# A change to a kernel

A Trainium2 kernel in raw Bass. Each change is traced through the code before it is run; then its result is given, and at the end why.

## The inputs

From the reference program:

~~~python
D_MODEL = 1024
BATCH = 1
SEQ = 1024
DEPTH = 1
DEC_BATCH = 1
DEC_SEQ = 1024
PAST_LEN = 128
D_MIX = D_MODEL
HEAD_DIM = 64
N_Q_HEADS = 8
N_KV_HEADS = 2
D_ATT = N_Q_HEADS * HEAD_DIM
D_KV = N_KV_HEADS * HEAD_DIM
D_LRU = D_MIX - D_ATT
N_LRU_BLOCKS = 8
LRU_BLOCK = D_LRU // N_LRU_BLOCKS
CONV_W = 4
CONV_PAD_LEFT = 2
LRU_C = 8.0
D_IN = D_ATT + 2 * D_KV + 2 * D_LRU
SPLITS = (D_ATT, D_ATT + D_KV, D_ATT + 2 * D_KV, D_ATT + 2 * D_KV + D_LRU)
GRID_W = 64
ROPE_THETA = 10000.0
ROPE_FREQS = HEAD_DIM // 4
Q_BLOCK = 128
N_EXPERTS = 64
TOP_K = 6
N_GROUPS = 8
TOPK_GROUPS = 4
D_EXPERT = 256
D_SHARED = 256
ROUTED_SCALE = 2.5
MOE_BLOCK = 128
N_MOD = 6
EPS = 1e-6
DN_ALPHA = (2.0 * DEPTH) ** 0.25
DN_BETA = (8.0 * DEPTH) ** -0.25
kernel_name = 'hybrid_rglru_gqa_moe_encoder'
~~~

The reference program's inputs, by name, type and shape:

~~~text
x_prompt: float32 [1, 1024, 1024]
x_sample: float32 [1, 1024, 1024]
c_prompt: float32 [1, 1024]
c_sample: float32 [1, 1024]
w_ada: float32 [1, 1024, 6144]
b_ada: float32 [1, 6144]
w_in: float32 [1, 1024, 1792]
q_norm_g: float32 [1, 64]
k_norm_g: float32 [1, 64]
conv_w: float32 [1, 4, 512]
conv_b: float32 [1, 512]
lru_wa: float32 [1, 2, 8, 64, 64]
lru_ba: float32 [1, 2, 512]
lru_wx: float32 [1, 2, 8, 64, 64]
lru_bx: float32 [1, 2, 512]
lru_lambda: float32 [1, 2, 512]
attn_out_g: float32 [1, 512]
lru_out_g: float32 [1, 512]
w_out: float32 [1, 1024, 1024]
ln1_g: float32 [1, 1024]
ln1_b: float32 [1, 1024]
w_router: float32 [1, 1024, 64]
router_bias: float32 [1, 64]
w_exp_in: float32 [1, 64, 1024, 512]
w_exp_out: float32 [1, 64, 256, 1024]
w_sh_in: float32 [1, 1024, 512]
w_sh_out: float32 [1, 256, 1024]
ln2_g: float32 [1, 1024]
ln2_b: float32 [1, 1024]
~~~

## The kernel

This version passes the check below. Parts that the changes do not touch are left out, as marked.

~~~python
from contextlib import ExitStack
import numpy as np
import concourse.bass as bass
from concourse import mybir
F32 = mybir.dt.float32
I32 = mybir.dt.int32
U32 = mybir.dt.uint32
ALU = mybir.AluOpType
ACT = mybir.ActivationFunctionType
AX = mybir.AxisListType
P = 128
D = 1024
KD = D // P
NB = 2
SEQ = 1024
T = NB * SEQ
NT = T // P
HD = 64
NQ = 8
NKV = 2
# ... lines 21 to 24 left out
KL = D_LRU // P
# ... lines 26 to 28 left out
EPS = 1e-6
# ... lines 30 to 32 left out
N_EXP = 64
# ... lines 34 to 36 left out
D_E = 256
ROUTED_SCALE = 2.5
GRID_W = 64
RING = 4
# ... lines 41 to 45 left out
    def __init__(self, eng, sem, trip=0, per=0, base=0):
        self.eng, self.sem, self.trip, self.per, self.base, self.n = eng, sem, trip, per, base, 0
# ... lines 48 to 53 left out
def front(nc, a, keep, hr, qx, cst, mod_d, lru_d, list_d, acc_d, u2_d, apart):
# ... lines 55 to 62 left out
    with ExitStack() as ctx:
        sb = lambda n, s, d=F32: ctx.enter_context(nc.sbuf_tensor("fr_" + n, s, d))
        ps = lambda n, s: ctx.enter_context(nc.psum_tensor("fr_" + n, s, F32))
        sem = lambda n: used.append(nc.alloc_semaphore("fr_" + n)) or used[-1]
        wq = sb("wq", [P, KD, D_QKV])
        wf = sb("wf", [P, 4, KD, P])
        uT = sb("uT", [P, KD, SEQ])
# ... lines 70 to 89 left out
        st = sb("stats", [P, 2, 2, 6])
# ... lines 91 to 160 left out
        def _(sp):
# ... lines 162 to 169 left out
            def features(n):
# ... lines 171 to 175 left out
                sp.dma_start(wf[:, n % 4, :, :], a["w_in"][:, col:col + P].rearrange("(k p) f -> p k f", p=P)).then_inc(wf_in[n % 4], 16)
# ... lines 177 to 180 left out
            def second(n):
# ... lines 182 to 184 left out
                sp.dma_start(w2[:, n % 6, :], a["w_ada"][k * P:(k + 1) * P, W2 + q * D:W2 + (q + 1) * D]).then_inc(w2_in[n % 6], 16)
# ... lines 186 to 196 left out
            for s in range(NB * SLOTS):
# ... lines 198 to 208 left out
                if s == 12:
                    sp.wait_ge(p2_mm, 32)
                    sp.dma_start(wq[:], a["w_in"][:, 0:D_QKV].rearrange("(k p) f -> p k f", p=P)).then_inc(wq_in, 16)
                    sp.dma_start(gain[:], a["qk_gain"].partition_broadcast(P)).then_inc(tab_in, 16)
                    sp.wait_ge(mod2_ready, 16)
                    for j in range(4):
                        sp.dma_start(mod_d[:, W2:].rearrange("b (q j f) -> j b q f", q=4, j=4)[j], mod2[32 * j:32 * j + NB, :, :]).then_inc(mod2_out, 16)
# ... lines 216 to 224 left out
        def _(pool):
# ... lines 226 to 246 left out
            nc.gpsimd.iota(fill[:, :, 0:1], [[0, 4], [1, P], [0, 1]], base=T, channel_multiplier=0).then_inc(fills, 1)
# ... lines 248 to 277 left out
        def _(act):
            def turn(g, k):
                u = turn_use[g, k]
                b, h = divmod(g, 2)
                act.wait_ge(pt_mm, u + 1)
                if g >= 2:
                    act.wait_ge(kv_mm, 4 * (h + 1))
                nc.scalar.activation(uT[:, k, h * 512:(h + 1) * 512], pT[:, u % 2, :], ACT.Identity, bias=modc[:, k, b:b + 1],
                                     scale=modc[:, KD + k, b:b + 1]).then_inc(pt_copied, 1)
            def feature(s):
# ... lines 288 to 290 left out
                if branch == 0:
                    if n:
                        act.wait_ge(xc_ready, n)
                    dst = xl[:, 2 + h * 512:2 + (h + 1) * 512]
                else:
                    if n >= 2:
                        act.wait_ge(lru_out[n % 2], 16 * (n // 2))
                    dst = gl[:, n % 2, h * 512:(h + 1) * 512]
                nc.scalar.activation(dst, pF[:, u % 2, :], ACT.Copy).then_inc(feat_copied, 1)
# ... lines 300 to 356 left out
            nc.scalar.activation(sc[:], c_[:], ACT.Silu).then_inc(silu_done, 1)
            nc.scalar.activation(sc32[:, :, 0:NB], c_[:], ACT.Silu).then_inc(silu_done, 1)
# ... lines 359 to 389 left out
        def _(dve):
# ... lines 391 to 410 left out
            def stats(n):
                x = x_of(n)
                dve.wait_ge(x_in[n % 8], 16 * (n // 8 + 1))
                for c in range(2):
                    i = nc.vector.bn_stats(st[:, n % 2, c, :], x[:, c * 512:(c + 1) * 512])
                step(i)
                passed(dve, apart)
                step(nc.vector.bn_aggr(mv[:, n % 4, :], st[:, n % 2, :, :].rearrange("p a s -> p (a s)")))
                nc.vector.tensor_scalar(ve[:, n % 4:n % 4 + 1], mv[:, n % 4, 1:2], EPS, None, ALU.add).then_inc(var_ready, 1)
# ... lines 420 to 423 left out
            def modulation():
# ... lines 425 to 428 left out
                for j in range(4):
                    m = slice(4 * j, 4 * j + 4)
                    nc.vector.scalar_tensor_tensor(modc[:, m, :], acc[:, j, :, 0:NB], float(j // 2),
                                                   bcol[:, m].unsqueeze(2).to_broadcast([P, 4, NB]), ALU.add, ALU.add).then_inc(modc_ready, 1)
# ... lines 433 to 537 left out
        def _(pe):
            def turn(g, k):
                u = turn_use[g, k]
                if k == 0:
                    pe.wait_ge(xn_ready, 4 * (g + 1))
                if u >= 2:
                    pe.wait_ge(pt_copied, u - 1)
                for j in range(4):
                    t = nc.tensor.transpose(pT[:, u % 2, j * P:(j + 1) * P], x_of(4 * g + j)[:, k * P:(k + 1) * P], ident)
                t.then_inc(pt_mm, 1)
                if k == KD - 1:
                    pe.wait_ge(pt_mm, u + 1)
                    pe.sem_inc(x_done, 1)
# ... lines 551 to 646 left out
def attention(nc, hr, mod_d, lru_d, w_out, chan_gain, qx, keep, lruT, shared, apart):
    qT, kT, v = keep
    wo, cg, cst, grow, mrow, rms = shared
    GQ = NQ // NKV
    KT = SEQ // P
# ... lines 652 to 654 left out
    with ExitStack() as ctx:
        sb = lambda n, s, d=F32: ctx.enter_context(nc.sbuf_tensor(n, s, d))
        ps = lambda n, s: ctx.enter_context(nc.psum_tensor(n, s, F32))
        sem = lambda n: used.append(nc.alloc_semaphore("at_" + n)) or used[-1]
# ... lines 659 to 675 left out
        pB = ps("at_pB", [P, 512])
        SS = 2 * P
        wo_in, gain_in, wo_folded, mods_in, once = (sem("wo_in"), sem("gain_in"), sem("wo_folded"), sem("mods_in"),
# ... lines 679 to 706 left out
        def _(sp):
# ... lines 708 to 710 left out
            for b in range(NB):
                sp.dma_start(lruT[:, :, b * SEQ:(b + 1) * SEQ], lru_d[:, b * SEQ:(b + 1) * SEQ].rearrange("(c p) t -> p c t", p=P)).then_inc(lru_in[b], 16)
# ... lines 713 to 730 left out
        def _(act):
# ... lines 732 to 737 left out
            def copy_0(n):
# ... lines 739 to 743 left out
                nc.scalar.activation(pT[:, m % 2, 0:KT // 2, at, :], pX[:, 0, :].rearrange("p (k q) -> p k q", q=P), ACT.Copy).then_inc(t0_copied, 1)
            exps(0)
            for n in range(END):
# ... lines 747 to 751 left out
                if m is not None:
# ... lines 753 to 755 left out
                    nc.scalar.activation(RR[:], pB[:, 0:2 * P].rearrange("p (i q) -> p i q", q=P), ACT.Copy).then_inc(rr_copied, 1)
                t = recurrence_tile(n, 0)
                if t is not None:
                    if t % KT == 0:
                        act.wait_ge(lru_in[t // KT], 16)
                    if t:
                        act.wait_ge(lsum_ready, t)
                    nc.scalar.activation(lsq[:], lruT[:, :, t * P:(t + 1) * P], ACT.Square).then_inc(lsq_ready, 1)
# ... lines 764 to 770 left out
        def _(dve):
# ... lines 772 to 776 left out
            def copy_1(n):
# ... lines 778 to 782 left out
                nc.vector.tensor_copy(pT[:, m % 2, KT // 2:KT, at, :], pX[:, 1, :].rearrange("p (k q) -> p k q", q=P)).then_inc(t1_copied, 1)
            def row_sums(m):
                dve.wait_ge(exp_ready, GQ * m + GQ)
# ... lines 786 to 789 left out
                nc.vector.tensor_copy(rrb[:], rr[:, at:at + GQ].rearrange("p (i g) -> p i g", g=NKV).unsqueeze(3).to_broadcast([P, 2, NKV, HD])).then_inc(rrb_ready, 1)
# ... lines 791 to 795 left out
            def fold(c):
                w, i = 1 - c // GQ, c % GQ
                if c == 0:
                    dve.wait_ge(gain_in, 16)
                    dve.wait_ge(wo_in, 16)
                    dve.wait_ge(mods_in, 16 * (1 + 2 * NB))
                nc.vector.scalar_tensor_tensor(wo[:, w, i, :], wo[:, w, i, :], cg[:, w, i:i + 1], grow[:], ALU.mult, ALU.mult).then_inc(wo_folded, 1)
            maxs(0)
            for n in range(END):
# ... lines 805 to 830 left out
                if t is not None and t < NB:
                    nc.vector.tensor_scalar(mrow[:, t, 1, :], mrow[:, t, 1, :], 1.0, None, ALU.add).then_inc(wo_folded, 1)
            dve.wait_ge(ssa_mm, NT)
            dve.wait_ge(ssl_mm, NT)
            nc.vector.tensor_scalar(var[:], pB[:, SS:SS + 2 * NT], ALPHA ** 2 / D_LRU, ALPHA ** 2 * EPS, ALU.mult, ALU.add).then_inc(var_ready, 1)
            dve.wait_ge(wo_folded, 2 * GQ + NB)
        @block.tensor
        def _(pe):
            ident, ones = cst[:, 0, :], cst[:, 2, :]
            def scores(n):
                t = n // NQ
                if n % NQ == 0 and t >= 2:
                    pe.wait_ge(q_in[t % 2], t // 2 * 32)
                if n >= 2:
                    pe.wait_ge(exp_ready, n - 1)
                i, g, b = n % NQ // 2, n % 2, t // KT
                for h in range(2):
                    rows = slice(h * HD, (h + 1) * HD)
                    q = qT[rows, i, t * P:(t + 1) * P] if h == g else qx[rows, t % 2, i, :]
                    m = nc.tensor.matmul(pS[:, n % 2, h * 512:(h + 1) * 512], q, kT[rows, b, g, :], start=True, stop=True)
                m.then_inc(s_mm, 1)
            def transposes(n):
                pe.wait_ge(exp_ready, n + 1)
                for h, (done, copied) in enumerate(((t0_mm, t0_copied), (t1_mm, t1_copied))):
# ... lines 855 to 858 left out
                    m.then_inc(done, 1)
            def values(m, part):
                if part == 0:
                    pe.wait_ge(t0_copied, GQ * (m + 1))
                    pe.wait_ge(t1_copied, GQ * (m + 1))
# ... lines 864 to 873 left out
            def row_sums(m):
# ... lines 875 to 877 left out
                for i in range(2):
                    r = nc.tensor.transpose(pB[:, i * P:(i + 1) * P], rrb[:, i, :, :].rearrange("p g d -> p (g d)"), ident)
                r.then_inc(rr_mm, 1)
            def square_sum(col, src, ready, t, done, copies):
# ... lines 882 to 884 left out
                nc.tensor.matmul(pB[:, SS + col + t:SS + col + t + 1], src[:], ones[:, 0:1], start=True, stop=True).then_inc(done, 1)
            scores(0)
            scores(1)
            for n in range(END):
                if n < HEADS:
                    transposes(n)
                if n + 2 < HEADS:
                    scores(n + 2)
                if 0 <= n // GQ - 1 < GROUPS:
                    values(n // GQ - 1, n % GQ)
                m = is_group(n, 5)
                if m is not None:
                    row_sums(m)
                t = recurrence_tile(n, 4)
                if t is not None:
                    square_sum(NT, lsum, lsum_ready, t, ssl_mm, turned(n))
                t = is_tile(n, 16)
                if t is not None:
# ... lines 903 to 905 left out
def experts(nc, ctx, u2_d, acc_d, count_d, block_d, left, weights, cst, places_left, banks, signals, apart):
    FH = 2 * D_E
    FC = D_E // P
    Q = D // 4
    S = 32
    wi, wo, g2, xg, raw, gidx, w_in, gathered, raw_in = left
    w_exp_in, w_exp_out = weights
    ident = cst[:, 0, :]
    wsi, wso, sl, hg, hT = places_left
    pL, pA, pY, pH, pG = banks
    tables_out, z_stored, z_ready = signals
    sem = lambda n: ctx.enter_context(nc.semaphore("ex_" + n))
    sidx = ctx.enter_context(nc.sbuf_tensor("ex_sidx", [P, 2], I32))
    piece = lambda flat, k, n=1: flat[:, k * 2 * P:(k + n) * 2 * P]
    xT = piece(wsi, 0, 8).rearrange("p (u k t) -> p u k t", u=2, k=KD)
    G, tokf = piece(wsi, 8, 4), piece(wsi, 12).rearrange("p (c t) -> p c t", c=2)
    tok, wgt, second = piece(wsi, 13).bitcast(I32), piece(wsi, 14), piece(wsi, 15)
    y = piece(wso, 8, 8).rearrange("p (u d) -> p u d", u=2)
    spread = piece(wso, 0, 4).rearrange("p (c g a j) -> p c g a j", c=2, g=4, a=4)
    quarter = piece(wso, 4, 4).bitcast(I32).rearrange("p (b g) -> p b g", g=4)
# ... lines 926 to 931 left out
    x_turned, h_mm, silu_ready, h_ready, g_mm, g_copied, y_mm, y_ready = (
        sem("x_turned"), sem("h_mm"), sem("silu_ready"), sem("h_ready"), sem("g_mm"), sem("g_copied"), sem("y_mm"), sem("y_ready"))
    MAXB = N_EXP + T * TOP_K // P
    def pairs(eng):
        return (eng.value_load(count_d[:, RING + N_EXP:RING + N_EXP + 1], min_val=N_EXP, max_val=MAXB) + 1) // 2
    def sync_part(sp):
        sp.sem_inc(w_in[RING - 1], 32)
        def load(r, src_in, src_out):
            sp.dma_start(wi[:, r, :, :], src_in).then_inc(w_in[r], 16)
            sp.dma_start(wo[:, r, :, :], src_out).then_inc(w_in[r], 16)
        for r in range(RING):
            if r:
                load(r, w_exp_in[r].rearrange("(k p) f -> p k f", p=P), w_exp_out[r].rearrange("(c p) d -> p c d", p=P))
                sp.wait_ge(w_in[r - 1], 32)
            sp.sem_inc(w_ready, 1)
        with sp.Fori(1, N_EXP // RING) as q:
            for r in range(RING):
                done = sp.value_load(count_d[:, bass.ds(q * RING + (r + 1), 1)], min_val=0, max_val=MAXB)
                sp.wait_ge(y_mm, done + 1)
                load(r, w_exp_in[bass.ds(q * RING + r, 1)].rearrange("a (k p) f -> p (a k) f", p=P),
                     w_exp_out[bass.ds(q * RING + r, 1)].rearrange("a (c p) d -> p (a c) d", p=P))
                sp.wait_ge(w_in[(r - 1) % RING], q * 32 + 32)
                sp.sem_inc(w_ready, 1)
        sp.wait_ge(w_in[RING - 1], (N_EXP // RING + 1) * 32)
# ... lines 956 to 996 left out
    def scalar_part(act):
        def silu(b):
            act.wait_ge(h_mm, b + 2)
            if not isinstance(b, int):
                act.wait_ge(h_ready, b)
            nc.scalar.activation(sl[:], pH[:, 0:D_E], ACT.Silu).then_inc(silu_ready, 1)
        act.wait_ge(entries_mm, 1)
        nc.scalar.activation(wgt, pA[:, 1, 0:2 * P], ACT.Copy).then_inc(entries_ready, 1)
# ... lines 1005 to 1021 left out
    def vector_part(dve):
        def turn(b, u):
            dve.wait_ge(gathered[u], (b - u) * 32 + 64)
            dve.wait_ge(h_mm, b)
            nc.vector.transpose(xT[:, u, :, :].rearrange("p k (g j) -> p g k j", g=4), xg[:, u, :, :].rearrange("p g (k i) -> p g k i", i=S)).then_inc(x_turned, 1)
        def gate(b):
            dve.wait_ge(silu_ready, b + 1)
            nc.vector.tensor_tensor(hg[:], sl[:], pH[:, D_E:FH], ALU.mult).then_inc(h_ready, 1)
        for c in range(2):
            dve.wait_ge(spread_mm, c + 1)
            nc.vector.tensor_copy(quarter[:, c * P:(c + 1) * P, :].rearrange("p b g -> p g b"), pL[:, c, :].rearrange("p (g b) -> p g b", g=4)).then_inc(quarter_ready, 1)
        turn(0, 0)
        dve.wait_ge(entries_mm, 2)
        nc.vector.tensor_scalar(second, pA[:, 0, 0:2 * P], float(SEQ) - 0.5, None, ALU.is_ge)
        nc.vector.tensor_copy(tok, pA[:, 0, 0:2 * P]).then_inc(entries_ready, 1)
        turn(1, 1)
        dve.wait_ge(entries_ready, 2)
        gate(0)
        dve.wait_ge(tables_out, 32)
        n = pairs(dve)
        with dve.Fori(0, n) as t:
            for u in range(2):
                b = t * 2 + u
                turn(b + 2, u)
                gate(b + 1)
# ... lines 1047 to 1052 left out
    def tensor_part(pe):
        pe.sem_inc(h_mm, 1)
# ... lines 1055 to 1059 left out
        for c in range(2):
            m = nc.tensor.transpose(pA[:, 1, c * P:(c + 1) * P], raw[:, c, :, 1].bitcast(F32), ident)
        m.then_inc(entries_mm, 1)
        for c in range(2):
            pe.wait_ge(spread_ready, 4 * (c + 1))
            for g in range(4):
                m = nc.tensor.transpose(pL[:, c, g * P:(g + 1) * P], spread[:, c, g, :, :].rearrange("p a j -> p (a j)"), ident)
            m.then_inc(spread_mm, 1)
        pe.wait_ge(tokf_ready, 1)
        for c in range(2):
            m = nc.tensor.transpose(pA[:, 0, c * P:(c + 1) * P], tokf[:, c, :], ident)
# ... lines 1071 to 1076 left out
        def gated(b):
            pe.wait_ge(h_ready, b + 1)
# ... lines 1079 to 1081 left out
        def first(b, u, e):
            pe.wait_ge(w_ready, e + 2)
            pe.wait_ge(x_turned, b + 1)
            if not isinstance(b, int):
                pe.wait_ge(h_ready, b)
            slot = e % RING
            for k in range(KD):
                if k == KD // 2 and not isinstance(b, int):
                    gated(b - 1)
                m = nc.tensor.matmul(pH[:], xT[:, u, k, :], wi[:, bass.ds(slot, 1), k, :].rearrange("p a f -> p (a f)"),
                                     start=(k == 0), stop=(k == KD - 1))
            m.then_inc(h_mm, 1)
# ... lines 1094 to 1114 left out
def mixing(nc, x, mod_d, w_out, weights, shared, keep, qx, lruT, u2_d, route, left, exp_weights, apart):
    wo, cg, cst, grow, mrow, rms = shared
    w_router, w_sh_in, w_sh_out, router_bias, ln1_rows, iota_d, token, quad_d = weights
    list_d, acc_d, count_d, block_d = route
    first_w, second_w, gates, xg, raw, gidx, w_in_exp, gathered, raw_in = left
    GQ = NQ // NKV
    NX = 3
    FC = D_E // P
    KT = NT // NB
    LATE = NT - 4
    with ExitStack() as ctx:
# ... lines 1126 to 1132 stand in the diff
        uT_last = qx[:].rearrange("p a i t -> p (a i) t")
        sl = sb("mx_silu", [P, D_E])
        hg = sb("mx_h", [P, D_E])
        hT = sb("mx_hT", [P, FC, P])
        g2 = sb("mx_g2", [P, D])
        half = sb("mx_half", [P, 1])
# ... lines 1139 to 1165 left out
        pL = ps("mx_pL", [P, 2, 512])
        pA = ps("mx_pA", [P, 2, 512])
        pU = ps("mx_pU", [P, 2, 512])
        pH = ps("mx_pH", [P, 512])
        pB = ps("mx_pB", [P, 512])
        late_cols = lambda i, a: lruT[:, :, (2 * (i - 1 - LATE) + a) * P:(2 * (i - 1 - LATE) + a + 1) * P]
        uT = lambda i, k: late_cols(i, k // 4)[:, k % 4, :] if LATE < i < NT else uT_last[:, k, :]
        rows = lambda i: xt[:, i % NX, :] if i < NT - 1 else g2[:]
        in_ln = lambda k: ln[:, 0, k * D_E:(k + 1) * D_E]
        silu_of = lambda i: in_ln(i - NT + 2) if NT - 2 <= i < NT else sl[:]
        gated_of = lambda i: in_ln(i - NT + 4) if NT - 2 <= i < NT else hg[:]
        bank_of = lambda i: pA[:, i - NT + 2, :] if NT - 2 <= i < NT else pH[:]
# ... lines 1178 to 1191 stand in the diff
        count_mm, tables_ready, tables_out, steps, tok0_ready = sem("count_mm"), sem("tables_ready"), sem("tables_out"), sem("dve_steps"), sem("tok0_ready")
        blocks_mm = sem("blocks_mm")
        gate_in, gate_diff, ids_in, gidx_ready = sem("gate_in"), sem("gate_diff"), sem("ids_in"), sem("gidx_ready")
        wsi_flat, wso_flat = wsi[:].rearrange("p k f -> p (k f)"), wso[:].rearrange("p b c d -> p (b c d)")
        exp_sync, exp_pool, exp_act, exp_places, exp_dve, exp_pe = experts(nc, ctx, u2_d, acc_d, count_d, block_d, left, exp_weights, cst, (wsi_flat, wso_flat, sl, hg, hT),
                                                               (pL, pA, pU, pH, pB), (tables_out, z_stored, z_ready), apart)
        block = ctx.enter_context(nc.Block())
        @block.sync
        def _(sp):
            def load_x(t):
                if t == NT - 1:
                    sp.wait_ge(wso_folded, NB * FC)
                elif t >= NX:
                    sp.wait_ge(z_stored[t % NX], 16 * (t // NX))
                sp.dma_start(rows(t), x[t * P:(t + 1) * P, :]).then_inc(x_in[t % NX], 16)
            def load_wo(c):
                if c >= 2:
                    sp.wait_ge(wo_folded, c - 1)
                sp.dma_start(stg[:, c % 2, :], w_out[:, 1 - c // GQ, c % GQ, :]).then_inc(stg_in[c % 2], 16)
            def store_z(t):
                sp.wait_ge(z_ready, t + 1)
                sp.dma_start(acc_d[t * P:(t + 1) * P, :], rows(t)).then_inc(z_stored[t % NX], 16)
            sp.dma_start(tokf[:], token).then_inc(tokf_in, 16)
            sp.dma_start(quad[:], quad_d).then_inc(tokf_in, 16)
# ... lines 1216 to 1227 stand in the diff
            load_wo(0)
            load_wo(1)
            for i in range(NT):
                if i == 1:
                    sp.wait_ge(wso_folded, FC)
                    sp.dma_start(g2[:], gate2(1)).then_inc(g2_in, 16)
                if i == KT - 1:
                    for c in range(2, 6):
                        load_wo(c)
                if 0 < i <= LATE:
                    store_z(i - 1)
                sp.wait_ge(u2_ready, i + 1)
                sp.dma_start(u2_d[i * P:(i + 1) * P, :], ut[:, i % 2, :]).then_inc(u2_stored[i % 2], 16)
                if i == KT - 1:
                    load_wo(6)
                    load_wo(7)
                if i and i + 2 < NT:
                    load_x(i + 2)
                if i == KT:
                    for b in range(NB):
                        sp.dma_start(gates[:, b, :], gate2(b)).then_inc(gate_in, 16)
            sp.wait_ge(pl_mm, NT)
            sp.wait_ge(pa_mm, NT)
            sp.dma_start(first_w[:, 0, :, :], exp_weights[0][0].rearrange("(k p) f -> p k f", p=P)).then_inc(w_in_exp[0], 16)
            sp.dma_start(second_w[:, 0, :, :], exp_weights[1][0].rearrange("(c p) d -> p c d", p=P)).then_inc(w_in_exp[0], 16)
            for r in range(2):
                sp.wait_ge(listed[r], 16 * TOP_K * NT // 2)
# ... lines 1255 to 1259 left out
            for t in range(LATE, NT):
                store_z(t)
            sp.wait_ge(h_mm, NT)
# ... lines 1263 to 1265 left out
        def _(pool):
# ... lines 1267 to 1270 left out
            for i in range(NT + 2):
                if i < NT:
                    pool.wait_ge(var1, i + 1)
                    nc.gpsimd.tensor_tensor(sm[:, R1:R1 + 1], sm[:, V1:V1 + 1], half[:], ALU.pow).then_inc(rstd1, 1)
                    pool.wait_ge(var2, i + 1)
                    nc.gpsimd.tensor_tensor(sm[:, R2:R2 + 1], sm[:, V2:V2 + 1], half[:], ALU.pow).then_inc(rstd2, 1)
                if i >= 2:
                    pool.wait_ge(slots_ready, i - 1)
# ... lines 1279 to 1296 left out
                                             bass.IndirectOffsetOnAxis(ap=gidx[:, 0, g:g + 1].bitcast(U32), axis=0)).then_inc(gathered[0], 16)
            exp_pool(pool)
        @block.scalar
        def _(act):
            def silu_table():
# ... lines 1302 to 1309 stand in the diff
                    c.then_inc(ut_copied, 1)
                else:
                    nc.scalar.activation(uT_last, pU[:].rearrange("p a (k t) -> p (a k) t", t=P), ACT.Copy).then_inc(ut_copied, 1)
            def silu(i):
                act.wait_ge(h_mm, i)
                if i == NT - 2:
                    act.wait_ge(x1_ready, NT)
                elif i == NT:
                    act.wait_ge(h_ready, LATE + 1)
                elif 1 < i < NT - 2:
                    act.wait_ge(h_ready, i - 1)
                nc.scalar.activation(silu_of(i), bank_of(i)[:, 0:D_E], ACT.Silu).then_inc(silu_ready, 1)
            def gated_rows(i):
                act.wait_ge(ht_mm, i)
                if i > 1:
# ... lines 1325 to 1331 stand in the diff
                silu_table()
            silu_table()
            for i in range(1, NT):
# ... lines 1335 to 1342 stand in the diff
            gated_rows(LATE + 1)
            silu(LATE + 2)
            silu(LATE + 3)
            silu(NT)
            for i in range(LATE + 2, NT + 1):
# ... lines 1348 to 1350 left out
        def _(dve):
# ... lines 1352 to 1356 left out
            def add_lru(i):
                z = rows(i)
                dve.wait_ge(pl_mm, i + 1)
                dve.wait_ge(x_in[i % NX], 16 * (i // NX + 1))
                nc.vector.scalar_tensor_tensor(z, pL[:].rearrange("p a f -> p (a f)"), rms[:, NT + i:NT + i + 1], z, ALU.mult, ALU.add).then_inc(l_added, 1)
            def add_att(i):
                z = rows(i)
                dve.wait_ge(pa_mm, i + 1)
                dve.wait_ge(l_added, i + 1)
                nc.vector.scalar_tensor_tensor(z, pA[:].rearrange("p a f -> p (a f)"), rms[:, i:i + 1], z, ALU.mult, ALU.add).then_inc(a_added, 1)
                dve.wait_ge(a_added, i + 1)
            def add_shared(i):
                z = rows(i)
                dve.wait_ge(y_mm, i + 1)
                nc.vector.scalar_tensor_tensor(z, z, ALPHA, result_of(i + 1)[:].rearrange("p a f -> p (a f)"), ALU.mult, ALU.add).then_inc(z_ready, 1)
            def fold_shared(b):
                if b == 0:
                    dve.wait_ge(w_in, 48)
                dve.wait_ge(g2_in, 16 * (b + 1))
                for c in range(FC):
                    nc.vector.tensor_tensor(wso[:, b, c, :], wso[:, b, c, :], g2[:], ALU.mult).then_inc(wso_folded, 1)
            def fold(c):
                w, j = 1 - c // GQ, c % GQ
                if c == 0:
                    dve.wait_ge(grow_in, 16)
# ... lines 1382 to 1392 stand in the diff
                if i == 0:
                    dve.wait_ge(ln_in, 16)
                z, u = rows(i), ut[:, i % 2, :]
                stats(z, 0, EPS / ALPHA ** 2, V1, var1)
                step(nc.vector.scalar_tensor_tensor(z, z, mv[:, 0, 0:1], ln[:, 0, :], ALU.subtract, ALU.mult))
# ... lines 1398 to 1415 stand in the diff
                if i == 0:
                    dve.wait_ge(r_in, 48)
                dve.wait_ge(ez_ready, i + 1)
                e = ez[:, (i + 1) % 2, :]
                step(nc.vector.tensor_scalar(e, e, 1.0, None, ALU.add))
                step(nc.vector.reciprocal(sg[:], e))
                step(nc.vector.tensor_tensor(ch[:], sg[:], rb[:], ALU.add))
# ... lines 1423 to 1432 left out
                step(nc.vector.tensor_tensor(gh[:], by_rank(iota[:, 0:N_GRP], TOP_GRP), by_item(gf[:, 0, 0:TOP_GRP], N_GRP), ALU.is_equal))
# ... lines 1434 to 1442 left out
                step(nc.vector.tensor_tensor(oh[:], by_rank(iota[:], TOP_K), by_item(gf[:, 1, 0:TOP_K], N_EXP), ALU.is_equal))
# ... lines 1444 to 1449 left out
            def ranks(i):
# ... lines 1451 to 1453 left out
                step(nc.vector.tensor_tensor(junk[:, 1, :, :], oh[:], pB[:, RNK:RNK + N_EXP].unsqueeze(1).to_broadcast([P, TOP_K, N_EXP]), ALU.mult))
# ... lines 1455 to 1462 left out
                nc.vector.tensor_copy(slots[:, r, :], rkk[:, 0:TOP_K]).then_inc(slots_ready, 1)
            def tables():
# ... lines 1465 to 1468 left out
                step(nc.vector.tensor_scalar(nblk, pL[:, 1, 0:N_EXP], 1.0 / P, 0.5 - 0.5 / P, ALU.mult, ALU.add))
# ... lines 1470 to 1486 left out
            def block_rows():
                dve.wait_ge(blocks_mm, 1)
                nc.vector.tensor_copy(block_row, pB[0:2, LOG:LOG + P]).then_inc(tables_ready, 1)
            def places():
                dve.wait_ge(gate_in, 32)
                nc.vector.tensor_tensor(gates[:, 1, :], gates[:, 1, :], gates[:, 0, :], ALU.subtract).then_inc(gate_diff, 1)
                dve.wait_ge(ids_in, 64)
# ... lines 1494 to 1505 stand in the diff
                    gate(LATE)
                if i == 0 or i == 2:
                    fold_shared(i // 2)
                if i == KT - 1:
                    for c in range(GQ, 2 * GQ):
# ... lines 1511 to 1518 left out
            gate(LATE + 1)
            gate(LATE + 2)
            tables()
            add_shared(LATE)
            gate(NT - 1)
            block_rows()
            add_shared(LATE + 1)
            places()
            exp_places(dve)
            add_shared(LATE + 2)
            add_shared(NT - 1)
            exp_dve(dve)
# ... lines 1531 to 1536 stand in the diff
                                         start=(j == 0), stop=(j == GQ - 1))
                return m
            def turn(i):
                pe.wait_ge(u2_ready, i)
                if i > 1:
                    pe.wait_ge(z_ready, min(i - 1, LATE))
                    pe.wait_ge(ut_copied, i - 1)
                for k in range(KD):
                    m = nc.tensor.transpose(pU[:, k // 4, (k % 4) * P:(k % 4 + 1) * P], ut[:, (i - 1) % 2, k * P:(k + 1) * P], ident)
                m.then_inc(ut_mm, 1)
            def shared_in(i, k0=0, k1=KD):
                if i == NT:
                    pe.wait_ge(ht_copied, LATE + 1)
                elif i > LATE + 1:
                    pe.wait_ge(a_added, NT)
                elif i > 1:
                    pe.wait_ge(ht_copied, i - 1)
# ... lines 1554 to 1561 stand in the diff
                pe.wait_ge(h_ready, i)
                for c in range(FC):
                    m = nc.tensor.transpose(bank_of(i)[:, c * P:(c + 1) * P], gated_of(i)[:, c * P:(c + 1) * P], ident)
# ... lines 1565 to 1571 stand in the diff
                pe.wait_ge(wso_folded, FC * ((i - 1) // KT + 1))
                if i > LATE + 1:
                    pe.wait_ge(z_ready, LATE + 2 if i == NT else LATE + 1)
                for h in range(2):
                    for c in range(FC):
                        m = nc.tensor.matmul(result_of(i)[:, h, :], hT[:, c, :], wso[:, (i - 1) // KT, c, h * 512:(h + 1) * 512], start=(c == 0), stop=(c == FC - 1))
                m.then_inc(y_mm, 1)
# ... lines 1579 to 1584 stand in the diff
                nc.tensor.matmul(pB[:, RNK:RNK + N_EXP], ones, Msum[:], start=False, stop=True).then_inc(rank_mm, 1)
            def block_experts():
# ... lines 1587 to 1622 stand in the diff
            pe.wait_ge(l_added, NT)
            logits(NT, pL[:, 0, 0:N_EXP])
            gated(LATE + 1)
            shared_out(LATE + 1)
            rank(NT - 1, NT - 1)
            shared_in(LATE + 2)
            shared_in(LATE + 3, 0, KD // 2)
            rank(NT, NT)
            nc.tensor.matmul(pL[:, 1, 0:N_EXP], ones, M[:], start=True, stop=False)
            nc.tensor.matmul(pL[:, 1, 0:N_EXP], ones, Msum[:], start=False, stop=True).then_inc(count_mm, 1)
            shared_in(LATE + 3, KD // 2, KD)
            shared_in(NT)
            block_experts()
            for i in range(LATE + 2, NT + 1):
                gated(i)
                shared_out(i)
            exp_pe(pe)
def output(nc, acc_d, ln2_rows, y_d, apart):
    with ExitStack() as ctx:
        sb = lambda n, s, d=F32: ctx.enter_context(nc.sbuf_tensor(n, s, d))
        sem = lambda n: ctx.enter_context(nc.semaphore("out_" + n))
        ln = sb("out_ln", [P, 2, D])
        half = sb("out_half", [P, 1])
        z = sb("out_z", [P, NT, D])
        junk = sb("out_junk", [P, 2, D])
# ... lines 1648 to 1653 left out
        ln_in, once, mean_ready, squared, var_ready, rstd_ready, centred, done, stored, steps = (
            sem("ln_in"), sem("once"), sem("mean_ready"), sem("squared"), sem("var_ready"), sem("rstd_ready"), sem("centred"), sem("done"),
# ... lines 1656 to 1660 left out
        def _(sp):
            for t in range(NT):
                if t == 1:
                    sp.dma_start(ln[:], ln2_rows.partition_broadcast(P)).then_inc(ln_in, 16)
                sp.dma_start(z[:, t, :], acc_d[t * P:(t + 1) * P, :]).then_inc(loaded[t], 16)
            for t in range(NT):
                sp.wait_ge(done, t + 1)
# ... lines 1668 to 1677 left out
        def _(act):
            def mean(n):
# ... lines 1680 to 1683 left out
                nc.scalar.activation(junk[:, 0, :], z[:, t, :], ACT.Copy, scale=-1.0 / D, accum_out=nmu[:, t:t + 1]).then_inc(mean_ready, 1)
# ... lines 1685 to 1698 left out
        def _(dve):
# ... lines 1700 to 1707 left out
            def variance(t):
                if t == 1:
                    nc.vector.tensor_scalar(ve[:, t:t + 1], mv[:, 1:2], EPS, None, ALU.add).then_inc(var_ready, 1)
                else:
                    dve.wait_ge(squared, turns.index(t) + 1)
                    nc.vector.tensor_scalar(ve[:, t:t + 1], sqs[:, t:t + 1], 1.0 / D, EPS, ALU.mult, ALU.add).then_inc(var_ready, 1)
# ... lines 1714 to 1716 left out
            for t in range(NT):
# ... lines 1718 to 1725 left out
                nc.vector.scalar_tensor_tensor(z[:, t, :], z[:, t, :], rstd[:, t:t + 1], ln[:, 1, :], ALU.mult, ALU.add).then_inc(done, 1)
def program(nc, a, scratch, y_d):
    mod_d = scratch("s_mod", (NB, N_MOD * D), F32)
    lru_d = scratch("s_lru", (D_LRU, T), F32)
    u2_d, acc_d = scratch("s_u2", (T + P, D), F32), scratch("s_acc", (T + P, D), F32)
# ... lines 1731 to 1734 left out
    with ExitStack() as ctx:
        sb = lambda n, s, d=F32: ctx.enter_context(nc.sbuf_tensor(n, s, d))
        keep = qT, kT, v = (sb("qT", [P, NQ // NKV, T]), sb("kT", [P, NB, NKV, SEQ // 2]), sb("v", [P, NT, NKV * HD]))
# ... lines 1738 to 1740 left out
        ring = sb("ring", [P, RING, KD, 2 * D_E])
        part = lambda k, inner: ring[:, 2 * k:2 * k + 2, :, :].rearrange("p a k f -> p (a k f)").rearrange("p (w f) -> p w f", w=inner)
        wo = part(0, 2).rearrange("p w (i d) -> p w i d", d=D)
        lruT = part(1, KL)
        cg, grow, mrow, rms = (sb("mx_cg", [P, 2, NQ // NKV]), sb("mx_grow", [P, D]), sb("mx_mrow", [P, NB, 2, D]), sb("mx_rms", [P, 2 * NT]))
        attention(nc, hr, mod_d, lru_d, a["w_out"], a["chan_gain"], qx, keep, lruT, (wo, cg, cst, grow, mrow, rms), apart)
        rows = (a["w_router"], a["w_sh_in"], a["w_sh_out"], a["router_bias"], a["ln1"], a["iota"], a["token"], a["quad"])
        first_w, second_w = ring, qT[:].rearrange("p r (c d) -> p r c d", d=D)
# ... lines 1749 to 1751 left out
        w_in = [shared.enter_context(nc.semaphore(f"ex_w_in{r}")) for r in range(RING)]
        gathered, raw_in = [shared.enter_context(nc.semaphore(f"ex_gathered{u}")) for u in range(2)], shared.enter_context(nc.semaphore("ex_raw_in"))
        left = (first_w, second_w, gates, xg, raw, gidx, w_in, gathered, raw_in)
        weights = (a["w_exp_in"], a["w_exp_out"])
        mixing(nc, a["x"], mod_d, a["w_out"], rows, (wo, cg, cst, grow, mrow, rms), keep, qx, lruT, u2_d, (list_d, acc_d, count_d, block_d), left, weights, apart)
# ... lines 1757 to 1765 left out
def layout(i):
# ... lines 1767 to 1775 left out
    out = {
        "x": np.concatenate([np.asarray(i["x_prompt"]), np.asarray(i["x_sample"])], 0).reshape(T, D),
        "cT": np.concatenate([np.asarray(i["c_prompt"]), np.asarray(i["c_sample"])], 0).reshape(NB, KD, P).transpose(2, 1, 0),
        "w_ada": w["w_ada"], "b_ada": w["b_ada"].reshape(1, -1), "b_cols": w["b_ada"][:2 * D].reshape(2 * KD, P).T, "w_in": w["w_in"],
# ... lines 1780 to 1784 left out
        "w_out": np.stack([w["w_out"][:D_ATT].reshape(NKV, G, HD, D).transpose(0, 2, 1, 3).reshape(P, G, D),
                           w["w_out"][D_ATT:].reshape(KL, P, D).transpose(1, 0, 2)], 1),
        "w_router": w["w_router"].reshape(KD, P, N_EXP).transpose(1, 0, 2), "router_bias": w["router_bias"],
        "ln1": np.stack([w["ln1_g"], w["ln1_b"]]), "ln2": np.stack([w["ln2_g"], w["ln2_b"]]),
        "w_exp_in": w["w_exp_in"].reshape(N_EXP, 4, KD, 32, 2 * D_E).transpose(0, 2, 1, 3, 4).reshape(N_EXP, D, 2 * D_E), "w_exp_out": w["w_exp_out"], "w_sh_in": w["w_sh_in"], "w_sh_out": w["w_sh_out"],
        "rope": rope_tables(),
        "consts": np.stack([np.eye(P), np.triu(np.ones((P, P)), 1), np.ones((P, P))], 1).astype(np.float32),
        "iota": np.arange(N_EXP, dtype=np.float32), "token": np.arange(P, dtype=np.float32).reshape(P, 1),
# ... lines 1793 to 1795 left out
def kernel(**inputs):
# ... lines 1797 to 1801 left out
    y = nc.dram_tensor("y", (T, D), F32, kind="ExternalOutput").ap()
    program(nc, args, lambda n, s, d: nc.dram_tensor(n, s, d, kind="Internal").ap(), y)
    got = run_bass_kernel_spmd(nc, [arrays], core_ids=[0]).results[0]["y"]
    return got[:SEQ].reshape(1, SEQ, D), got[SEQ:].reshape(1, SEQ, D)
~~~

## The check

Each version is built for the chip and then run in the instruction-level simulator with its race detector on. The run must end, and the outputs must be finite and agree with the reference within bounds. A version can fail by a data race, a semaphore race, a deadlock, NaN or inf, wrong values, a read of memory that it has not written, or a refusal by the build. The simulator fills memory that was never written with NaN and refuses most reads of bytes that still belong to an earlier tile.

## Change 1, to the kernel above

~~~diff
--- before.py
+++ after.py
@@ -1126,7 +1126,7 @@
         sb = lambda n, s, d=F32: ctx.enter_context(nc.sbuf_tensor(n, s, d))
         ps = lambda n, s: ctx.enter_context(nc.psum_tensor(n, s, F32))
         sem = lambda n: ctx.enter_context(nc.semaphore("mx_" + n))
-        wr, wsi, wso = sb("mx_wr", [P, KD, N_EXP]), sb("mx_wsi", [P, KD, 2 * D_E]), sb("mx_wso", [P, NB, D_E // P, D])
+        wsi, wso = sb("mx_wsi", [P, KD, 2 * D_E + N_EXP]), sb("mx_wso", [P, NB, D_E // P, D])
         rb, ln, iota, tokf = sb("mx_rb", [P, N_EXP]), sb("mx_ln", [P, 2, D]), sb("mx_iota", [P, N_EXP]), sb("mx_tokf", [P, 1])
         attT, stg, ut = keep[0], keep[1][:].rearrange("p b g t -> p b (g t)"), keep[2][:].rearrange("p (s n) d -> p s (n d)", s=2)
         xt = sb("mx_x", [P, NX, D])
@@ -1178,14 +1178,14 @@
         result_of = lambda i: pL if i == NT - 1 else pU
         block_row = junk[0:2, 1, 0:2, :].rearrange("p a e -> p (a e)").bitcast(I32)
         R1, R2, V1, V2 = range(4)
-        LOG, RNK = 0, 64
+        UP, LOG, RNK = 0, D_E, D_E + N_EXP
         once, x_in, stg_in, wo_folded = sem("once"), [sem(f"x_in{s}") for s in range(NX)], [sem("stg_in0"), sem("stg_in1")], sem("wo_folded")
         grow_in, tokf_in, ln_in, w_in, r_in = sem("grow_in"), sem("tokf_in"), sem("ln_in"), sem("w_in"), sem("r_in")
         pl_mm, pa_mm, l_added, a_added = sem("pl_mm"), sem("pa_mm"), sem("l_added"), sem("a_added")
         var1, rstd1, x1_ready, z_stored, var2, rstd2, u2_ready, u2_stored = (
             sem("var1"), sem("rstd1"), sem("x1_ready"), [sem(f"z_stored{s}") for s in range(NX)], sem("var2"), sem("rstd2"), sem("u2_ready"),
             [sem("u2_stored0"), sem("u2_stored1")])
-        ut_mm, ut_copied, h_mm, silu_ready, h_ready, ht_mm, ht_copied = (sem("ut_mm"), sem("ut_copied"), sem("h_mm"), sem("silu_ready"), sem("h_ready"),
+        up_mm, ut_mm, ut_copied, h_mm, silu_ready, h_ready, ht_mm, ht_copied = (sem("up_mm"), sem("ut_mm"), sem("ut_copied"), sem("h_mm"), sem("silu_ready"), sem("h_ready"),
                                                                         sem("ht_mm"), sem("ht_copied"))
         log_mm, ez_ready, y_mm, z_ready, g2_in, wso_folded = sem("log_mm"), sem("ez_ready"), sem("y_mm"), sem("z_ready"), sem("g2_in"), sem("wso_folded")
         m_ready, rank_mm, slots_ready, listed = sem("m_ready"), sem("rank_mm"), sem("slots_ready"), [sem("listed0"), sem("listed1")]
@@ -1216,12 +1216,12 @@
             load_x(0)
             sp.dma_start(ln[:], ln1_rows.partition_broadcast(P)).then_inc(ln_in, 16)
             load_x(1)
-            sp.dma_start(wsi[:], w_sh_in.rearrange("(k p) f -> p k f", p=P)).then_inc(w_in, 16)
+            sp.dma_start(wsi[:, :, 0:2 * D_E], w_sh_in.rearrange("(k p) f -> p k f", p=P)).then_inc(w_in, 16)
             gate2 = lambda b: mod_d[b:b + 1, 5 * D:6 * D].partition_broadcast(P)
             for b in range(NB):
                 sp.dma_start(wso[:, b, :, :], w_sh_out.rearrange("(c p) d -> p c d", p=P)).then_inc(w_in, 16)
             sp.dma_start(g2[:], gate2(0)).then_inc(g2_in, 16)
-            for dst, src in ((wr[:], w_router), (rb[:], router_bias.partition_broadcast(P)), (iota[:], iota_d.partition_broadcast(P))):
+            for dst, src in ((wsi[:, :, 2 * D_E:], w_router), (rb[:], router_bias.partition_broadcast(P)), (iota[:], iota_d.partition_broadcast(P))):
                 sp.dma_start(dst, src).then_inc(r_in, 16)
             load_x(2)
             sp.dma_start(grow[:], mod_d[1:2, 2 * D:3 * D].partition_broadcast(P)).then_inc(grow_in, 16)
@@ -1302,8 +1302,10 @@
                 nc.scalar.activation(dummy[:], cst[:, 0, 0:1], ACT.Silu)
             def turned(i):
                 act.wait_ge(ut_mm, i)
-                if i > 1:
-                    act.wait_ge(log_mm, i - 1)
+                if 1 < i <= LATE + 1:
+                    act.wait_ge(up_mm, i - 1)
+                elif i > 1:
+                    act.wait_ge(log_mm, i - 1 - LATE)
                 if LATE < i < NT:
                     for a in range(2):
                         c = nc.scalar.activation(late_cols(i, a), pU[:, a, :].rearrange("p (k t) -> p k t", t=P), ACT.Copy)
@@ -1325,7 +1327,10 @@
                     act.wait_ge(y_mm, i - 1)
                 nc.scalar.activation(hT[:], bank_of(i)[:, 0:FC * P].rearrange("p (c t) -> p c t", t=P), ACT.Copy).then_inc(ht_copied, 1)
             def scores(i, logits):
-                act.wait_ge(log_mm, i)
+                if i <= LATE:
+                    act.wait_ge(up_mm, i)
+                else:
+                    act.wait_ge(log_mm, i - LATE)
                 if i > 2:
                     act.wait_ge(m_ready, i - 2)
                 nc.scalar.activation(ez[:, i % 2, :], logits, ACT.Exp, scale=-1.0).then_inc(ez_ready, 1)
@@ -1335,8 +1340,9 @@
                 turned(i)
                 if i <= LATE:
                     silu(i)
+                scores(i, pB[:, LOG:LOG + N_EXP])
+                if i <= LATE:
                     gated_rows(i)
-                scores(i, pB[:, LOG:LOG + N_EXP])
             silu(LATE + 1)
             turned(NT)
             scores(NT, pL[:, 0, 0:N_EXP])
@@ -1382,11 +1388,13 @@
                 dve.wait_ge(stg_in[c % 2], 16 * (c // 2 + 1))
                 dve.wait_ge(pa_mm if w == 0 else pl_mm, KT)
                 nc.vector.scalar_tensor_tensor(wo[:, w, j, :], stg[:, c % 2, :], cg[:, w, j:j + 1], grow[:], ALU.mult, ALU.mult).then_inc(wo_folded, 1)
-            def stats(z, which, eps, var_col, done):
+            def stats(z, which, eps, var_col, done, amid=None):
                 for c in range(2):
                     s = nc.vector.bn_stats(st[:, c, :], z[:, c * 512:(c + 1) * 512])
                 step(s)
                 passed(dve, apart)
+                if amid is not None:
+                    gate(amid)
                 step(nc.vector.bn_aggr(mv[:, which, :], st[:].rearrange("p a s -> p (a s)")))
                 nc.vector.tensor_scalar(sm[:, var_col:var_col + 1], mv[:, which, 1:2], eps, None, ALU.add).then_inc(done, 1)
             def norms(i):
@@ -1398,18 +1406,20 @@
                 dve.wait_ge(rstd1, i + 1)
                 nc.vector.scalar_tensor_tensor(z, z, sm[:, R1:R1 + 1], ln[:, 1, :], ALU.mult, ALU.add).then_inc(x1_ready, 1)
                 dve.wait_ge(x1_ready, i + 1)
-                stats(z, 1, EPS, V2, var2)
+                stats(z, 1, EPS, V2, var2, i - 1 if 0 < i <= LATE else None)
                 if i >= 2:
                     dve.wait_ge(u2_stored[i % 2], 16 * (i // 2))
                     dve.wait_ge(ut_mm, i - 1)
                 step(nc.vector.scalar_tensor_tensor(u, z, mv[:, 1, 0:1], mrow[:, i // KT, 1, :], ALU.subtract, ALU.mult))
-                if 0 < i <= LATE:
-                    add_shared(i - 1)
                 dve.wait_ge(rstd2, i + 1)
                 nc.vector.scalar_tensor_tensor(u, u, sm[:, R2:R2 + 1], mrow[:, i // KT, 0, :], ALU.mult, ALU.add).then_inc(u2_ready, 1)
             def gate(i):
                 dve.wait_ge(silu_ready, i + 1)
-                nc.vector.tensor_tensor(gated_of(i + 1), silu_of(i + 1), bank_of(i + 1)[:, D_E:2 * D_E], ALU.mult).then_inc(h_ready, 1)
+                up = bank_of(i + 1)[:, D_E:2 * D_E]
+                if i < LATE:
+                    dve.wait_ge(up_mm, i + 1)
+                    up = pB[:, UP:UP + D_E]
+                nc.vector.tensor_tensor(gated_of(i + 1), silu_of(i + 1), up, ALU.mult).then_inc(h_ready, 1)
             def router(i):
                 by_rank = lambda a, n: a.unsqueeze(1).to_broadcast([P, n, a.shape[1]])
                 by_item = lambda a, n: a.unsqueeze(2).to_broadcast([P, a.shape[1], n])
@@ -1494,12 +1504,12 @@
                 nc.vector.tensor_scalar(gidx[:, 0, :], ids[:], 4.0, quad[:], ALU.mult, ALU.add).then_inc(gidx_ready, 1)
                 dve.wait_ge(gate_diff, 1)
             for i in range(NT):
+                if 1 < i <= LATE + 1:
+                    add_shared(i - 2)
                 add_lru(i)
                 if i == KT - 1:
                     for c in range(GQ):
                         fold(c)
-                if 0 < i <= LATE:
-                    gate(i - 1)
                 add_att(i)
                 norms(i)
                 if i == NT - 1:
@@ -1531,6 +1541,14 @@
         @block.tensor
         def _(pe):
             ident, tri, ones = cst[:, 0, :], cst[:, 1, :], cst[:, 2, :]
+            def lru_half(i, h):
+                if i and h == 0:
+                    pe.wait_ge(l_added, i)
+                if i == KT and h == 0:
+                    pe.wait_ge(wo_folded, GQ)
+                m = project(pL, 1, lruT, i, h)
+                if h:
+                    m.then_inc(pl_mm, 1)
             def project(out, which, src, i, h):
                 for j in range(GQ):
                     m = nc.tensor.matmul(out[:, h, :], src[:, j, i * P:(i + 1) * P], wo[:, which, j, h * 512:(h + 1) * 512],
@@ -1554,8 +1572,20 @@
                 else:
                     pe.wait_ge(w_in, 48)
                     pe.wait_ge(r_in, 48)
+                if i <= LATE:
+                    for k in range(KD):
+                        m = nc.tensor.matmul(pH[:, 0:D_E], uT(i, k), wsi[:, k, 0:D_E], start=(k == 0), stop=(k == KD - 1))
+                    m.then_inc(h_mm, 1)
+                    if i > 1:
+                        pe.wait_ge(ez_ready, i - 1)
+                    if i > 2:
+                        pe.wait_ge(slots_ready, i - 2)
+                    for k in range(KD):
+                        m = nc.tensor.matmul(pB[:, 0:D_E + N_EXP], uT(i, k), wsi[:, k, D_E:], start=(k == 0), stop=(k == KD - 1))
+                    m.then_inc(up_mm, 1)
+                    return
                 for k in range(k0, k1):
-                    m = nc.tensor.matmul(bank_of(i), uT(i, k), wsi[:, k, :], start=(k == 0), stop=(k == KD - 1))
+                    m = nc.tensor.matmul(bank_of(i), uT(i, k), wsi[:, k, 0:2 * D_E], start=(k == 0), stop=(k == KD - 1))
                 if k1 == KD:
                     m.then_inc(h_mm, 1)
             def gated(i):
@@ -1565,7 +1595,7 @@
                 m.then_inc(ht_mm, 1)
             def logits(i, out):
                 for k in range(KD):
-                    m = nc.tensor.matmul(out, uT(i, k), wr[:, k, :], start=(k == 0), stop=(k == KD - 1))
+                    m = nc.tensor.matmul(out, uT(i, k), wsi[:, k, 2 * D_E:], start=(k == 0), stop=(k == KD - 1))
                 m.then_inc(log_mm, 1)
             def shared_out(i):
                 pe.wait_ge(ht_copied, i)
@@ -1579,6 +1609,7 @@
             def rank(i, read):
                 pe.wait_ge(m_ready, i)
                 pe.wait_ge(ez_ready, read)
+                pe.wait_ge(h_ready, min(read, LATE))
                 if i > 1:
                     pe.wait_ge(slots_ready, i - 1)
                 nc.tensor.matmul(pB[:, RNK:RNK + N_EXP], tri, M[:], start=True, stop=False)
@@ -1587,36 +1618,36 @@
                 pe.wait_ge(slots_ready, NT)
                 pe.wait_ge(tables_ready, 2)
                 nc.tensor.transpose(pB[0:2, LOG:LOG + P], wk[:, 0:2], ident).then_inc(blocks_mm, 1)
+            lru_half(0, 0)
+            lru_half(0, 1)
             for i in range(NT):
                 if i:
-                    pe.wait_ge(l_added, i)
-                if i == KT:
-                    pe.wait_ge(wo_folded, GQ)
-                project(pL, 1, lruT, i, 0)
-                project(pL, 1, lruT, i, 1).then_inc(pl_mm, 1)
-                if i:
-                    turn(i)
                     pe.wait_ge(a_added, i)
                 if i == KT:
                     pe.wait_ge(wo_folded, 2 * GQ)
                 project(pA, 0, attT, i, 0)
                 if i:
+                    turn(i)
+                project(pA, 0, attT, i, 1).then_inc(pa_mm, 1)
+                if i:
                     pe.wait_ge(ut_copied, i)
                 if 0 < i <= LATE:
                     shared_in(i)
-                project(pA, 0, attT, i, 1).then_inc(pa_mm, 1)
-                if 0 < i <= LATE:
+                    lru_half(i + 1, 0)
                     gated(i)
-                if i:
-                    if i > 1:
-                        pe.wait_ge(ez_ready, i - 1)
-                    if i > 2:
-                        pe.wait_ge(slots_ready, i - 2)
+                    lru_half(i + 1, 1)
+                    shared_out(i)
+                elif i:
+                    if i == LATE + 1:
+                        pe.wait_ge(h_ready, LATE)
+                    pe.wait_ge(ez_ready, i - 1)
+                    pe.wait_ge(slots_ready, i - 2)
                     logits(i, pB[:, LOG:LOG + N_EXP])
-                if 0 < i <= LATE:
-                    shared_out(i)
                 if i >= 2:
                     rank(i - 1, i)
+                if (i == 0 or i > LATE) and i + 1 < NT:
+                    lru_half(i + 1, 0)
+                    lru_half(i + 1, 1)
             shared_in(LATE + 1)
             turn(NT)
             pe.wait_ge(ut_copied, NT)
~~~

### Trace

1. The hunks in order.
- `mx_wr` is gone. `wsi` becomes [P, 8, 576], with router columns at 512:576.
- `LOG, RNK = 0, 64` becomes `UP, LOG, RNK = 0, 256, 320` in bank pB. Semaphore `up_mm` is new.
- SP loads the two parts of `wsi`. Its loop is otherwise untouched.
- ACT: `turned` and `scores` wait on `up_mm` up to tile 12, then on `log_mm` less 12. `scores` moves ahead of `gated_rows`.
- DVE: `gate(i-1)` moves into the second `stats`. `add_shared(i-1)` leaves `norms(i)`, and `add_shared(i-2)` now opens iteration i for i = 2..13. `gate` reads the up half from pB while i < 12.
- PE: `lru_half` runs one tile ahead, `shared_in` is split into pH and pB, `rank` gains an `h_ready` wait, and the loop is reordered.

2. Weights. `wsi[:, :, 0:2 * D_E]` is counted by `w_in` (48) and `wsi[:, :, 2 * D_E:]` by `r_in` (48). `shared_in(1)` waits for both before any read. Size per partition is 8*576*4 = 18432 bytes, equal to the old 16384 + 2048, so space does not grow. The expert part takes `wsi_flat` pieces 0 to 15, columns 0 to 4095 of 4608, in bounds. The flat view stays contiguous.

3. pB layout. The up group writes columns 0:320 (1280 bytes), rank writes 320:384, and `block_experts` writes 256:384. All fit one 2 KiB bank. `start=True` clears the bank's bits, but the up group and the rank group follow each other on PE and neither stays open across the other. Operands are legal: PE writes fp32 to PSUM, and gate takes one PSUM input and one SBUF input.

4. Does PE overwrite pB under a reader? Before the pB part of `shared_in(i)`, PE has passed `gated(i-1)` (`h_ready >= i-1`), `ez_ready >= i-1` and `slots_ready >= i-2`. `rank(i-1, i)` waits for `ez_ready >= i` and `h_ready >= min(i, 12)`. At i = 13, `pe.wait_ge(h_ready, LATE)` precedes `logits`. PE's writes are covered.

5. Do ACT and DVE read pB together? `scores(i)` waits for `up_mm >= i` and reads 256:320. `gate(i-1)` waits for `silu_ready >= i` and `up_mm >= i`, and reads 0:256. No `ez_ready` wait stands in the printed `gate`, and ACT's `scores` has no `h_ready` wait of its own for that tile. Both can start on one `up_mm` increment. The Trainium skill's PSUM page counts two engines reading one bank and quadrant at once as a collision. This is a possible fault from tile 1 on, dependent on timing and on whether the detector pairs reads.

6. First trips for progress. PE sets `pl_mm`=1, then `pa_mm`=1; DVE adds tile 0, `l_added`=1, and PE sets `pl_mm`=2. At i = 1 PE turns tile 0, sets `pa_mm`=2, `h_mm`=1, `up_mm`=1, then `lru_half(2, 0)` waits for `l_added >= 2`, which `add_lru(1)` gives. ACT does `silu(1)` and `scores(1)`; DVE does `gate(0)` amid `norms(1)`, giving `h_ready`=1. PE then runs `gated(1)`, `lru_half(2, 1)` and `shared_out(1)`, so `y_mm`=1. DVE i = 2 opens with `add_shared(0)`: `z_ready`=1. PE i = 2 `turn(2)` needs `z_ready >= 1` and `u2_ready >= 2`, both reached. No cycle here.

7. SP against the later `add_shared`. `store_z(i-1)` in SP iteration i waits for `z_ready >= i`, which now arrives only at the opening of DVE iteration i+1. Which later items on SP does DVE iteration i itself need?
- x tile i comes from SP iteration i-2. Behind `z_ready >= i-2` that is available.
- `u2_stored` for i-2 also comes from SP iteration i-2, also available.
- g2 for `fold_shared(1)` at DVE i = 2 is issued in SP i = 1 ahead of `store_z(0)`, available.
Ordinary trips pass. The staged projection weights at KT-1 = 7 are the remaining item.

8. Trip i = 7. On SP the order is:
- `for c in range(2, 6): load_wo(c)`,
- `store_z(6)`, that is `sp.wait_ge(z_ready, 7)`,
- `sp.wait_ge(u2_ready, 8)` and the u2 store,
- `load_wo(6)`, `load_wo(7)`.

On DVE, iteration 7 opens with `add_shared(5)`. Calls 0 to 5 have then run, so `z_ready` = 6. `add_lru(7)` follows (`pl_mm` = 8 was issued by PE in its trip 6), then fold(0..3). Their stages come from the preamble and from `load_wo(2)`, `load_wo(3)`, which wait for `wo_folded` 1 and 2. These complete. `add_att(7)` and `norms(7)` with `gate(6)` also complete.

Next is `for c in range(GQ, 2 * GQ):` under `if i == KT - 1`, in the same iteration. Its body is left out. It must be where columns 4 to 7 are folded, since PE waits for `wo_folded >= 8` at i = 8 and the only other printed loop over folds covers 0..3. fold(4) and fold(5) find `load_wo(4)` and `load_wo(5)`. fold(6) waits for `stg_in[0] >= 16 * (6 // 2 + 1)` = 64, the fourth load into stage 0, which is `load_wo(6)`.

9. Can SP reach `load_wo(6)`? It stands at `z_ready >= 7`. Only `add_shared` raises `z_ready`, and the seventh call, `add_shared(6)`, is the first action of DVE iteration 8. DVE stands in fold(6) of iteration 7. SP waits for DVE and DVE waits for SP. Before the change `norms(7)` ran `add_shared(6)`, ahead of these folds; the moved block took that increment past them. ACT and PE cannot help: PE finishes `shared_out(7)`, so `y_mm`=7, and then stalls at tile 8. Its `add_lru(8)` and `wo_folded` waits depend on DVE too.

10. Remaining places. `log_mm` totals tiles 13..16, so `log_mm >= i - 12` for i = 13..16 asks for 1..4, and `turned(14)` asks for 1; consistent. `turned(13)` waits for `up_mm >= 12`, reached. `add_shared` covers 0..11 in the loop (i = 2..13), and the tail starts at `add_shared(LATE)`, so none is lost. `pl_mm` reaches 16 through `lru_half(15)` at i = 14. These would be sound if reached.

11. Weighing. The cycle at tile 7 holds on every schedule: `z_ready` is 6 where SP needs 7, and `load_wo(6)` sits behind that wait. The unordered ACT and DVE reads of pB come earlier, but they depend on overlap and on read pairs being reported. The forecast is a deadlock between SP and DVE at i = 7, with a bank conflict on pB as the lesser alternative.

Verdict before the run: it deadlocks (chance of passing: 3 in 100).

### Result

The version failed with a data race.

~~~text
PsumBankConflict: PSUM bank conflict (core 0): Activation READ(mx_pB) and the earlier DVE READ(mx_pB) both use PSUM bank 7, partitions 0-31, and nothing orders them: the earlier instruction is DVE instruction #1081 and engine Activation is only synchronized with DVE instructions through #1068.
Prior Instruction I-9401 : DVE TensorTensor wait:S[mx_up_mm]>=1 out=[dt.float32@mx_h_set:[[256, 128], [1, 256]]] in=[dt.float32@mx_silu_set:[[256, 128], [1, 256]], dt.float32@mx_pB_set:[[512, 128], [1, 256]]] op=AluOpType.mult  update:S[mx_h_ready]++1
Current Instruction I-9090 : ACT Activation wait:S[mx_up_mm]>=1 out=[dt.float32@mx_ez_set+64:[[128, 128], [1, 64]]] in=[dt.float32@mx_pB_set+256:[[512, 128], [1, 64]], 0, -1, 0] func=ActivationFunctionType.Exp  update:S[mx_ez_ready]++1
~~~

## Trying a fix

Step 5 found it: at `mx_up_mm>=1` ACT's `Exp` reads `mx_pB` 256:320 while DVE #1081, `gate(0)`, reads 0:256; ACT knows DVE only through #1068. `gate` must follow `ez_ready`. Steps 8 and 9 hold too, so `store_z` must follow `load_wo(7)`.

~~~diff
--- before.py
+++ after.py
@@ -1235,6 +1235,4 @@
                     for c in range(2, 6):
                         load_wo(c)
-                if 0 < i <= LATE:
-                    store_z(i - 1)
                 sp.wait_ge(u2_ready, i + 1)
                 sp.dma_start(u2_d[i * P:(i + 1) * P, :], ut[:, i % 2, :]).then_inc(u2_stored[i % 2], 16)
@@ -1242,4 +1240,6 @@
                     load_wo(6)
                     load_wo(7)
+                if 0 < i <= LATE:
+                    store_z(i - 1)
                 if i and i + 2 < NT:
                     load_x(i + 2)
@@ -1419,4 +1419,5 @@
                 if i < LATE:
                     dve.wait_ge(up_mm, i + 1)
+                    dve.wait_ge(ez_ready, i + 1)
                     up = pB[:, UP:UP + D_E]
                 nc.vector.tensor_tensor(gated_of(i + 1), silu_of(i + 1), up, ALU.mult).then_inc(h_ready, 1)
~~~

`scores(i)` now precedes `gate(i-1)`, and PE's `gated(i)` puts the next `up_mm` behind that gate, so both directions are ordered. `scores(i)` needs only `m_ready >= i-2`, so the new wait should close no cycle. At trip 7 `load_wo(6)` and `load_wo(7)` no longer stand behind `z_ready >= 7`, and `store_z(i-1)` still precedes `load_x(i+2)`. The remaining risk is the order of `router` and `ranks` in left-out DVE lines; a pass is likely. Chance of passing: 85 in 100.

The patched version passed the check.

The pass bears out the race: with `ez_ready` awaited, `gate` follows `scores` (not run on a chip). This cures it and keeps the split. Given up is any overlap of those two pB reads on ACT and DVE. "`scores(i)` needs only `m_ready >= i-2`" leaves out its wait for `up_mm >= i` and its place behind `silu(i)` on ACT; `gate(i-1)` already awaits both, so `m_ready` is the only further wait. "Steps 8 and 9 hold too" is too firm: the body under `range(GQ, 2 * GQ)` is left out, so the cycle is likely only, and no run tested the `store_z` hunk alone.

## Why change 1 failed

The deciding rule comes from the Trainium skill's PSUM page: two engines on one bank and quadrant conflict, reads against reads and disjoint columns included. Before the change `gate` read the up half from pH, a bank apart from the router's pB. The page measured ACT-read with DVE-read raising the error and returning wrong data, so a chip would be harmed when the two overlap, and one increment releases both.

The trace in hindsight. Step 5 had the exact pair and tile, but its closing hedge, "dependent on timing and on whether the detector pairs reads", was already wrong. Step 11 went wrong by setting the pB reads below the deadlock. The PSUM page names reads against reads, and an unordered pair needs no real overlap to be reported: "nothing orders them" is a matter of semaphore waits. The lines step 5 cited fix that on every schedule, and tile 1 comes before tile 7.

The second fault is likely real, but no run showed it: fold(6)'s place under `range(GQ, 2 * GQ)` rests on a left-out body. The patched version does not have this cycle. `load_wo(6)` and `load_wo(7)` now come before `store_z(6)`, behind a `z_ready` of 6 at most, from `store_z(5)`, which six calls of `add_shared` give.

To carry over. When a change moves a PSUM result into a bank that another engine also reads, list every access to that bank and its 32-partition quadrants, and ask for an order by semaphore waits, direct or through a third engine, between each two on different engines that share a quadrant, reads of disjoint columns included. Rank an unordered pair met at tile 1 above a hang at a later tile.
